# A change to a kernel

A Trainium2 kernel in raw Bass for eight cores. Each change is traced through the code before it is run; then its result is given, and at the end why.

## The inputs

From the reference program:

~~~python
D_MODEL = 2048
BATCH = 2
SEQ = 8192
DEPTH = 1
HEAD_DIM = 64
N_Q_HEADS = 16
N_KV_HEADS = 2
Q_PER_KV = N_Q_HEADS // N_KV_HEADS
ATTN_WIDTH = N_Q_HEADS * HEAD_DIM
KV_WIDTH = N_KV_HEADS * HEAD_DIM
WINDOW = 128
BLOCK = 128
ROPE_THETA = 10000.0
CONV_WIDTH = D_MODEL - ATTN_WIDTH
SHORT_CONV_K = 3
MIX_WIDTH = ATTN_WIDTH + CONV_WIDTH
IN_WIDTH = ATTN_WIDTH + 2 * KV_WIDTH + 3 * CONV_WIDTH
D_FF = 5632
FFN_CONV_K = 3
LN_EPS = 1e-5
DEEPNORM_ALPHA = (2 * DEPTH) ** 0.25
DEEPNORM_BETA = (8 * DEPTH) ** -0.25
NEG_INF = -1e30
def setup_inputs(seed: int = 0) -> dict:
    key = jax.random.key(seed)
    ks = jax.random.split(key, 12)
    f32 = jnp.float32
    x = jax.random.normal(ks[0], (BATCH, SEQ, D_MODEL), f32)
    w_in = jax.random.normal(ks[1], (DEPTH, D_MODEL, IN_WIDTH), f32) * D_MODEL ** -0.5
    attn_sinks = jax.random.normal(ks[2], (DEPTH, N_Q_HEADS), f32) * 0.5
    short_conv_w = jax.random.normal(ks[3], (DEPTH, SHORT_CONV_K, CONV_WIDTH), f32) * SHORT_CONV_K ** -0.5
    w_out = jax.random.normal(ks[4], (DEPTH, MIX_WIDTH, D_MODEL), f32) * (MIX_WIDTH ** -0.5 * DEEPNORM_BETA)
    ln1_g = 1.0 + 0.02 * jax.random.normal(ks[5], (DEPTH, D_MODEL), f32)
    ln1_b = 0.02 * jax.random.normal(ks[6], (DEPTH, D_MODEL), f32)
    ffn_w_up = jax.random.normal(ks[7], (DEPTH, D_MODEL, 2 * D_FF), f32) * D_MODEL ** -0.5
    ffn_conv_w = jax.random.normal(ks[8], (DEPTH, FFN_CONV_K, 2 * D_FF), f32) * FFN_CONV_K ** -0.5
    ffn_w_down = jax.random.normal(ks[9], (DEPTH, D_FF, D_MODEL), f32) * (D_FF ** -0.5 * DEEPNORM_BETA)
    ln2_g = 1.0 + 0.02 * jax.random.normal(ks[10], (DEPTH, D_MODEL), f32)
    ln2_b = 0.02 * jax.random.normal(ks[11], (DEPTH, D_MODEL), f32)
    return {"x": x, "w_in": w_in, "attn_sinks": attn_sinks, "short_conv_w": short_conv_w,
            "w_out": w_out, "ln1_g": ln1_g, "ln1_b": ln1_b, "ffn_w_up": ffn_w_up,
            "ffn_conv_w": ffn_conv_w, "ffn_w_down": ffn_w_down, "ln2_g": ln2_g, "ln2_b": ln2_b}
~~~

## The kernel

This version passes the check below. Parts that the changes do not touch are left out, as marked.

~~~python
import contextlib
import numpy as np
import concourse.bass as bass
import concourse.mybir as mybir
from concourse.bass_utils import run_bass_kernel_spmd
F32 = mybir.dt.float32
BF16 = mybir.dt.bfloat16
U16 = mybir.dt.uint16
ALU = mybir.AluOpType
AF = mybir.ActivationFunctionType
AXX = mybir.AxisListType.X
ALL = (0, 1, 2, 3, 4, 5, 6, 7)
CONV = (0, 1, 2, 3)
SB, PTB, OB = ((4,), (5,)), (6,), (7,)
class Cfg:
    def __init__(self):
        self.D, self.KC, self.F = 2048, 16, 5632
        self.T, self.NU, self.NB = 1024, 2, 8
        self.NW, self.ND = 256, 8
        self.FCH, self.FQ, self.CQ = 44, 4, 11
        self.BATCH, self.SEQ, self.NCORES = 2, 8192, 8
        self.alpha = 2.0 ** 0.25
def tiles(a, b, step):
    out = []
    while a < b:
        n = min(step, b - a)
        out.append((a, n))
        a += n
    return out
class Signal:
    def __init__(self, sem, name, table, step=1):
        self.s, self.name, self.table, self.step, self.n = sem, name, table, step, 0
    def up(self, key=None):
        self.n += self.step
        if key is not None:
            self.table[self.name, key] = self.n
        return self.step
    def at(self, key):
        return self.table.get((self.name, key), self.step)
class Banks:
    def __init__(self, table):
        self.table, self.n, self.uses, self.turn = table, 0, [0] * 8, {}
    def take(self, key, among):
        r = self.turn.get(among, 0)
        self.turn[among] = r + 1
        b = among[r % len(among)]
        k = self.uses[b]
        self.uses[b] += 1
        self.table["bank", key] = (b, k)
        self.table["place", key] = self.n
        self.n += 1
        return b, k
    def of(self, key):
        return self.table.get(("bank", key), (0, 0))
    def place(self, key):
        return self.table.get(("place", key), 0)
def build_program(cfg):
    table = {}
    _build(cfg, table)
    return _build(cfg, table)
def _build(cfg, table):
    c = cfg
    D, KC, T, NU, NB, NW, ND = c.D, c.KC, c.T, c.NU, c.NB, c.NW, c.ND
    FCH, FQ, CQ = c.FCH, c.FQ, c.CQ
    XW = 256 + T
    MW = 2 + T
    HS = 4096
    NHS = 8
    HALO = NB
    nc = bass.Bass("TRN2", target_bir_lowering=False)
    def din(name, shape):
        return nc.dram_tensor(name, list(shape), F32, kind="ExternalInput").ap()
# ... lines 73 to 89 left out
    out_d = nc.dram_tensor("out", [NU, T, D], F32, kind="ExternalOutput").ap()
    RX, M, H, Z, G, RING, CONST = 41024, 32832, 16384, 65536, 16384, NHS * HS, 6144
    ARENA = RX + M + H + Z + G + RING + CONST
    assert ARENA <= 207 * 1024, ARENA
    es = contextlib.ExitStack()
    with es:
        arena = es.enter_context(nc.sbuf_tensor("arena", [128, ARENA // 4], F32))
        ps = es.enter_context(nc.psum_tensor("ps", [128, 8, 512], F32))
        def view(base, dtype, shape):
            esz = 2 if dtype == BF16 else 4
            n = int(np.prod(shape)) * esz
            ap = arena[:, base // 4:(base + n + 3) // 4]
            if dtype != F32:
                ap = ap.bitcast(dtype)
            if len(shape) == 2:
                ap = ap.rearrange("p (a b) -> p a b", a=shape[0])
            elif len(shape) == 3:
                ap = ap.rearrange("p (a b c) -> p a b c", a=shape[0], b=shape[1])
            return ap
        class Alloc:
            def __init__(self, base, size):
                self.cur, self.limit = base, base + size
            def get(self, dtype, shape):
                esz = 2 if dtype == BF16 else 4
                n = (int(np.prod(shape)) * esz + 3) // 4 * 4
                v = view(self.cur, dtype, shape)
                self.cur += n
                assert self.cur <= self.limit, ("region overflow", self.cur - self.limit)
                return v
        base, cur = {}, 0
# ... lines 120 to 123 left out
        x1T = view(base["RX"], BF16, [KC, MW])
        zh = view(base["RX"] + KC * MW * 2, F32, [D])[0:2]
        mixT = view(base["M"], BF16, [KC, MW])
        cosT = view(base["M"], F32, [XW])
        sinT = view(base["M"] + XW * 4, F32, [XW])
        ma = Alloc(base["M"], M)
        ubuf = ma.get(F32, [4, MW])
        acc_a = ma.get(F32, [T])
        acc_g = ma.get(F32, [T])
        hT = [ma.get(BF16, [T]) for _ in range(4)]
        hT += [view(base["H"] + 2 * T * i, BF16, [T]) for i in range(CQ - 4)]
        krot = view(base["H"], BF16, [XW])
        v = view(base["H"] + XW * 2, BF16, [NB + 2, 128])
        swp = [view(base["H"] + 8192 + 2048 * i, F32, [512]) for i in range(2)]
        rt0 = [view(base["H"] + 12288 + 2048 * i, F32, [512]) for i in range(2)]
        xb = [view(base["H"] + 4096 * i, BF16, [D]) for i in range(2)]
        xp = view(base["H"] + 8192, F32, [NB, NW])
        z = view(base["Z"], F32, [NB, D])
        za = Alloc(base["Z"], Z)
        qrot = za.get(BF16, [8, MW])
        assert za.cur <= base["Z"] + 3 * D * 4
        za.cur = base["Z"] + 3 * D * 4
        cs = [za.get(F32, [512]) for _ in range(2)]
        chbuf = [za.get(F32, [T + 4]) for _ in range(2)]
        cacc = [za.get(F32, [MW]) for _ in range(2)]
        prob = [za.get(BF16, [512]) for _ in range(3)]
        pdp = [za.get(BF16, [2, 512]) for _ in range(2)]
        ga = Alloc(base["G"], G)
        ln_g = ga.get(F32, [D])
        ln_b = ga.get(F32, [D])
# ... lines 154 to 168 left out
        rstd = ca.get(F32, [NB + 1])
        HALF = D // 2
# ... lines 171 to 177 left out
        def ring(slot, shape):
            return view(side[slot] if slot in side else base["RING"] + slot * HS, BF16, shape)
        def signal(name, step=1):
            return Signal(es.enter_context(nc.semaphore(name)), name, table, step)
        banks = Banks(table)
        full = [es.enter_context(nc.semaphore("ps_full%d" % b)) for b in range(8)]
        free = [es.enter_context(nc.semaphore("ps_free%d" % b)) for b in range(8)]
# ... lines 185 to 188 left out
        for i, at in enumerate((KC * MW * 2, 0, CQ * NW * 2, 2 * CQ * NW * 2)):
# ... lines 190 to 201 left out
        kept = signal("kept")
        carried = signal("carried")
        tapped = signal("tapped")
        conv_step = signal("conv_step")
        attn_step = signal("attn_step")
        expd = signal("expd")
        ln_step = signal("ln_step")
        sd_ready = signal("sd_ready")
        normed = signal("normed")
        scaled = signal("scaled")
        shifted = signal("shifted")
        x1_row = signal("x1_row")
        x1_halo = signal("x1_halo")
        ffn_step = signal("ffn_step")
        silu_done = signal("silu_done")
        h_done = signal("h_done")
        KT = [[(126, 258), (384, 256), (640, 256), (896, 384)], tiles(256, XW, 512)]
        QT = [[(254, 130), (384, 256), (640, 256), (896, 384)], tiles(256, XW, 512)]
        CT = [tiles(252, XW, 343), tiles(256, XW, 512)]
        BT = [tiles(254, XW, 342), tiles(256, XW, 512)]
        VG = [[(0, 3), (3, 2), (5, 2), (7, 3)], [(2, 4), (6, 4)]]
        FT = tiles(0, MW, 342)
        ROWS = [[HALO] + list(range(NB)), list(range(NB))]
        STEPS = [[(p, i) for p in range(4) for i in range(1 if u == 0 else 2, NB + 2)] for u in range(NU)]
        def queries(i):
            return (0, 2) if i == 1 else (2 + (i - 2) * 128, 128)
        def first_order(u):
            if u == 0:
                head = []
                for t in range(4):
                    head += [("k", 0, t), ("v", 0, t)] + [("q", j, t) for j in range(t)]
                    if t < 3:
                        head += [("q", t, k) for k in range(t + 1)]
            else:
                head = [(name, j, t) for t in range(2) for name, j in (("k", 0), ("v", 0), ("q", 0), ("q", 1))]
            return head + [("q", j, t) for j in range(2 if u else 3, 8) for t in range(len(QT[u]))]
        def conv_order(u):
# ... lines 239 to 254 left out
                s += 1
            return order
        def row_tail(rows, behind):
            order = [(n, r) for n in range(4) for r in rows]
            order += [(n, r) for r in rows[:2] for n in range(4, ND - 1)] + [(ND - 1, r) for r in rows[:2]]
            order += [(n, r) for r in rows[2:len(rows) - behind] for n in range(4, ND)]
            return order + [(n, r) for n in range(4, ND) for r in rows[len(rows) - behind:] if behind]
        def out_order(u):
            rows = ROWS[u]
            order = [("wo", n, r) for n, r in row_tail(rows, 2)]
            after = {}
            for k, r in enumerate(rows):
                after["wo", ND - 1, r] = [("scale", 0, r)]
                if k < len(rows) - 2:
                    after["wo", ND - 1, r] = ([("T", 0, rows[k - 2])] * (k > 1) + [("scale", 0, r)]
                                              + [("cast", 0, rows[k - 1])] * (k > 0))
            after["wo", 4, rows[-1]] = [("T", 0, rows[-4])]
            after["wo", 6, rows[-1]] = [("cast", 0, rows[-3])]
            return [x for item in order for x in [item] + after.get(item, [])]
        def up_order(u):
            order = [("up", 0, 0), ("T", 0, NB - 3), ("cast", 0, NB - 2), ("up", 1, 0), ("up", 0, 1), ("cast", 0, NB - 1),
                     ("up", 1, 1), ("T", 0, NB - 2), ("T", 0, NB - 1), ("up", 0, 2), ("up", 1, 2)]
            return order + [("up", ch, t) for ch in range(2, CQ) for t in range(len(FT))]
        def down_order(u, q):
            if q < FQ - 1:
                return [(n, r) for n in range(ND) for r in range(NB)]
            if u + 1 < NU:
                return row_tail(list(range(NB)), 2)
            order = [(0, r) for r in range(NB)] + [(n, r) for r in range(2) for n in range(1, 4)]
            order += [(n, r) for r in range(2) for n in range(4, ND)]
            return order + [(n, r) for r in range(2, NB) for n in range(1, ND)]
        def rows_of(t):
            t0, n = FT[t]
            return [r for r in range(NB) if 2 + r * 128 < t0 + n and 2 + (r + 1) * 128 > t0]
        def mix_rows(r):
            return (0, 2, 1) if r == HALO else (2 + 128 * r, 128, r + 2)
        def zrow(r):
            return zh if r == HALO else z[:, r, :]
        wplan, wlast, wseq = {}, {}, []
        pos = [0]
        def place(key, src, shape, halves, last_group):
            if halves == 2 and pos[0] % 2:
                pos[0] += 1
            slot = pos[0] % NHS
            pos[0] += halves
            wplan[key] = (slot, shape)
            wseq.append((key, src, [wlast[slot + i] for i in range(halves) if slot + i in wlast]))
            for i in range(halves):
                wlast[slot + i] = last_group
# ... lines 304 to 327 left out
        def landed(eng, key):
            b, k = banks.of(key)
            eng.wait_ge(full[b], k + 1)
            return b
        def taken(eng, key):
            b, k = banks.of(key)
            eng.wait_ge(free[b], k + 1)
        block = es.enter_context(nc.Block())
        @block.tensor
        def _(pe):
            def begin(key, among=ALL):
                b, k = banks.take(key, among)
                if k:
                    pe.wait_ge(free[b], k)
                return b
            def weights(key):
                slot, shape = wplan[key]
                pe.wait_ge(w_in_slot[slot].s, w_in_slot[slot].at(key))
                return ring(slot, shape)
            def chunk(b, w, src, t0, n):
                for kc in range(KC):
                    ins = pe.matmul(ps[:, b, 0:n], w[:, kc, :], src[:, kc, t0:t0 + n], start=(kc == 0), stop=(kc == KC - 1))
                ins.then_inc(full[b], 1)
            def scores(u, s):
                p, i = STEPS[u][s]
                q0, nq = queries(i)
                bs = [begin((u, "S", s, kv), SB[kv]) for kv in range(2)]
                for cj in range(2):
                    for kv in range(2):
# ... lines 357 to 362 left out
                        if cj == 1:
                            ins.then_inc(full[bs[kv]], 1)
            def turned(u, s):
                p, i = STEPS[u][s]
                nq = queries(i)[1]
                b = begin((u, "PT", s), PTB)
                pe.wait_ge(attn_step.s, attn_step.at((u, s, "prob")))
                pT = ps[:, b, :].bitcast(BF16)
                for g in range(4):
                    ins = pe.transpose(pT[:, g * nq:(g + 1) * nq], prob[s % 3][0:nq, g * 128:(g + 1) * 128], ident[0:nq, 0:nq])
                ins.then_inc(full[b], 1)
            def weighted(u, s):
                p, i = STEPS[u][s]
                nq = queries(i)[1]
                b = begin((u, "O", s), OB)
                taken(pe, (u, "PT", s))
                for kv in range(2):
                    p0 = 64 * kv
                    prev = vc[:, p0:p0 + 64] if u and i == 2 else v[:, i - 1, p0:p0 + 64]
                    pe.matmul(ps[p0:p0 + 64, b, 0:2 * nq], v[:, i, p0:p0 + 64], pdp[s % 2][:, 0, 2 * nq * kv:2 * nq * (kv + 1)],
                              start=True, stop=False)
                    ins = pe.matmul(ps[p0:p0 + 64, b, 0:2 * nq], prev, pdp[s % 2][:, 1, 2 * nq * kv:2 * nq * (kv + 1)],
                                    start=False, stop=True)
                ins.then_inc(full[b], 1)
            def row_turned(u, r):
                nr = 2 if r == HALO else 128
                pe.wait_ge(x1_row.s, x1_row.at((u, r)))
                for k in range(2):
                    b = begin((u, "x1T", r, k))
                    pT = ps[:, b, :].bitcast(BF16)
                    for j in range(8):
                        kc = 8 * k + j
                        ins = pe.transpose(pT[:, j * nr:(j + 1) * nr], xb[ROWS[u].index(r) % 2][0:nr, kc * 128:(kc + 1) * 128],
                                           ident[0:nr, 0:nr])
                    ins.then_inc(full[b], 1)
            def up(u, ch, t):
                t0, n = FT[t]
                if ch < 2:
                    if u:
                        pe.wait_ge(x1_halo.s, 1)
                    for r in rows_of(t) + ([] if u else [HALO]):
                        for k in range(2):
                            taken(pe, (u, "x1T", r, k))
                for h in range(2):
                    chunk(begin((u, "up", ch, t, h)), weights((u, "up", ch, h)), x1T, t0, n)
            for u in range(NU):
                for kind, j, t in first_order(u):
                    if kind == "k":
                        for i in range(4):
                            pe.wait_ge(x_in[t][i].s, x_in[t][i].at(u))
                        chunk(begin((u, "k", t)), weights((u, "k")), xT, KT[u][t][0], KT[u][t][1])
                    elif kind == "q":
                        chunk(begin((u, "q", j, t)), weights((u, "q", j)), xT, QT[u][t][0], QT[u][t][1])
                    else:
                        w = weights((u, "v"))
                        if u == 0 and t == 0:
                            pe.wait_ge(set_up.s, set_up.at("xzero"))
                        k0, nk = VG[u][t]
                        b = begin((u, "v", t))
                        for i in range(nk):
                            for kc in range(KC):
                                ins = pe.matmul(ps[:, b, i * 128:(i + 1) * 128], xT[:, kc, (k0 + i) * 128:(k0 + i + 1) * 128],
                                                w[:, kc, :], start=(kc == 0), stop=(kc == KC - 1))
                        ins.then_inc(full[b], 1)
                if u == 0:
                    for i in (4, 5, 6, 7, 8):
                        pe.wait_ge(const_in[i].s, 16)
                ns = len(STEPS[u])
                for kind, a, t in conv_order(u):
# ... lines 432 to 465 left out
                for q in range(FQ):
# ... lines 467 to 484 left out
                    for n, r in down_order(u, q)[NB:]:
                        w = weights((u, "dn", q, n))
                        b = begin((u, "dn", q, n, r))
                        for cq in range(CQ):
                            ins = pe.matmul(ps[:, b, 0:NW], hT[cq][:, r * 128:(r + 1) * 128], w[:, cq, :], start=(cq == 0),
                                            stop=(cq == CQ - 1))
                        ins.then_inc(full[b], 1)
        @block.scalar
        def _(act):
            rope_no = [0]
            def swap(u, name, n):
                k = rope_no[0]
                rope_no[0] += 1
                if k >= 2:
                    act.wait_ge(rot.s, k - 1)
                b = landed(act, (u,) + name)
                for d0, s0 in ((0, 32), (32, 0), (64, 96), (96, 64)):
                    ins = act.activation(out=swp[k % 2][d0:d0 + 32, 0:n], in_=ps[s0:s0 + 32, b, 0:n], func=AF.Copy)
                ins.then_inc(swapped.s, swapped.up((u,) + name))
            def exps(u, s):
                p, i = STEPS[u][s]
# ... lines 506 to 509 left out
                for g in range(4):
# ... lines 511 to 513 left out
                    if cj == 1:
                        ins.then_inc(free[b], 1)
                act.activation(out=aesc[sl][0:nq, :], in_=asc[sl][0:nq, :], func=AF.Exp).then_inc(expd.s, expd.up((u, s)))
            def attn_out(u, s):
                p, i = STEPS[u][s]
                q0, nq = queries(i)
                b = landed(act, (u, "O", s))
                act.activation(out=mixT[:, 2 * p:2 * p + 2, q0:q0 + nq], in_=ps[:, b, 0:2 * nq].rearrange("p (a b) -> p a b", a=2),
                               func=AF.Copy).then_inc(free[b], 1)
            def root(u, key, r):
                nr = 2 if r == HALO else 128
                act.wait_ge(ln_step.s, ln_step.at((key, r, "mv")))
                act.activation(out=rstd[0:nr, r:r + 1], in_=mv[0:nr, r, 1:2], func=AF.Sqrt, bias=eps[0:nr, :]).then_inc(
                    sd_ready.s, sd_ready.up((key, r)))
            def scale(u, key, r):
                nr = 2 if r == HALO else 128
                act.wait_ge(ln_step.s, ln_step.at((key, r, "rs")))
                act.wait_ge(scaled.s, scaled.at((key, r)))
                act.activation(out=zrow(r), in_=zrow(r), func=AF.Copy, scale=rstd[0:nr, r:r + 1]).then_inc(
                    normed.s, normed.up((key, r)))
            def row_cast(u, r):
                k = ROWS[u].index(r)
                nr = 2 if r == HALO else 128
                if k >= 2:
                    landed(act, (u, "x1T", ROWS[u][k - 2], 1))
                act.wait_ge(shifted.s, shifted.at(((u, 1), r)))
                act.activation(out=xb[k % 2][0:nr, :], in_=zrow(r), func=AF.Copy).then_inc(x1_row.s, x1_row.up((u, r)))
            def row_back(u, r):
                for k in range(2):
                    b = landed(act, (u, "x1T", r, k))
                    pT = ps[:, b, :].bitcast(BF16)
                    if r == HALO:
                        ins = act.activation(out=x1T[:, 8 * k:8 * k + 8, 0:2], in_=pT[:, 0:16].rearrange("p (a b) -> p a b", a=8),
                                             func=AF.Copy, scale=flag)
                    else:
                        ins = act.activation(out=x1T[:, 8 * k:8 * k + 8, 2 + 128 * r:130 + 128 * r],
                                             in_=pT[:, 0:1024].rearrange("p (a b) -> p a b", a=8), func=AF.Copy)
                    ins.then_inc(free[b], 1)
            def up(u, ch, t):
                t0, n = FT[t]
                if t == 0 and ch >= 2:
                    act.wait_ge(h_done.s, h_done.at((u, ch - 2)))
                for h in range(2):
                    b = landed(act, (u, "up", ch, t, h))
                    act.activation(out=ubuf[:, 2 * (ch % 2) + h, t0:t0 + n], in_=ps[:, b, 0:n], func=AF.Copy).then_inc(free[b], 1)
                if t == len(FT) - 1:
                    act.wait_ge(ffn_step.s, ffn_step.at((u, ch, 0, 0)))
                    act.activation(out=acc_a, in_=acc_a, func=AF.Silu).then_inc(silu_done.s, silu_done.up((u, ch)))
            act.wait_ge(const_in[3].s, 16)
            act.wait_ge(set_up.s, set_up.at("eps"))
            for u in range(NU):
                for kind, j, t in first_order(u):
# ... lines 566 to 569 left out
                    else:
                        k0, nk = VG[u][t]
                        b = landed(act, (u, "v", t))
                        act.activation(out=v[:, k0:k0 + nk, :], in_=ps[:, b, 0:nk * 128].rearrange("p (a b) -> p a b", a=nk),
                                       func=AF.Copy).then_inc(free[b], 1)
                if u:
                    for i in range(NB):
                        act.wait_ge(out_sent[i].s, out_sent[i].at(u - 1))
                ns = len(STEPS[u])
                for kind, a, t in conv_order(u):
# ... lines 580 to 584 left out
                    elif kind == "C":
                        k = a * len(CT[u]) + t
                        if u and t == 0:
                            if a >= 2:
                                act.wait_ge(conv_step.s, conv_step.at((u, a - 2, 0)))
                            act.activation(out=chbuf[a % 2][:, 2:4], in_=convc[:, a, :], func=AF.Copy).then_inc(
                                carried.s, carried.up((u, a)))
                        if k >= 2:
                            taken(act, (u, "H", (k - 2) // len(CT[u]), (k - 2) % len(CT[u])))
                        b = landed(act, (u, "C", a, t))
                        n = CT[u][t][1]
                        act.activation(out=cs[k % 2][:, 0:n], in_=ps[:, b, 0:n], func=AF.Copy).then_inc(free[b], 1)
                    elif kind == "H" and t == len(CT[u]) - 1:
                        taken(act, (u, "H", a, t))
                        if u:
                            act.wait_ge(carried.s, carried.at((u, a)))
                        else:
                            act.activation(out=convc[:, a, :], in_=chbuf[a % 2][:, T + 2:T + 4], func=AF.Copy).then_inc(
                                kept.s, kept.up(("conv", a)))
                        if a >= 2:
                            taken(act, (u, "B", a - 2, len(BT[u]) - 1))
                        c0 = 2 if u else 0
                        act.activation(out=cacc[a % 2][:, c0:MW], in_=chbuf[a % 2][:, c0 + 2:MW + 2], func=AF.Copy,
                                       scale=scw[:, 3 * a + 2:3 * a + 3]).then_inc(tapped.s, tapped.up((u, a)))
                if u == 0:
                    act.activation(out=kc_, in_=krot[:, (NB + 1) * 128:(NB + 2) * 128], func=AF.Copy)
                    act.activation(out=vc, in_=v[:, NB + 1, :], func=AF.Copy).then_inc(kept.s, kept.up("kv"))
                if u:
                    landed(act, (u, "wo", 0, 0))
                    act.wait_ge(kept.s, kept.at("x1"))
                    act.activation(out=x1T[:, :, 0:2], in_=x1c, func=AF.Copy).then_inc(x1_halo.s, x1_halo.up(u))
                for kind, n, r in out_order(u):
                    if kind == "wo" and n == ND - 1:
                        root(u, (u, 1), r)
                    elif kind == "scale":
                        scale(u, (u, 1), r)
                    elif kind == "cast":
                        row_cast(u, r)
                    elif kind == "T":
                        row_back(u, r)
                for kind, ch, t in up_order(u):
                    if kind == "up":
                        up(u, ch, t)
                    elif kind == "cast":
                        row_cast(u, t)
                    else:
                        row_back(u, t)
                        if u == 0 and t == NB - 1:
                            for k in range(2):
                                taken(act, (u, "x1T", t, k))
                            act.activation(out=x1c, in_=x1T[:, :, T:T + 2], func=AF.Copy).then_inc(kept.s, kept.up("x1"))
                for q in range(1, FQ):
                    for ch in range(q * CQ, (q + 1) * CQ):
                        for t in range(len(FT)):
                            up(u, ch, t)
                for n, r in down_order(u, FQ - 1):
                    if n == ND - 1:
# ... lines 642 to 645 left out
        def _(dve):
            rope_no = [0]
            def rope(u, name, t0, n):
                k = rope_no[0]
                rope_no[0] += 1
                key = (u,) + name
                if k >= 2:
                    dve.wait_ge(rot.s, k - 1)
                dve.wait_ge(swapped.s, swapped.at(key))
                b = banks.of(key)[0]
                dve.tensor_tensor(out=rt0[k % 2][:, 0:n], in0=ps[:, b, 0:n], in1=cosT[:, t0:t0 + n], op=ALU.mult).then_inc(free[b], 1)
                dve.tensor_tensor(out=swp[k % 2][:, 0:n], in0=swp[k % 2][:, 0:n], in1=sinT[:, t0:t0 + n], op=ALU.mult).then_inc(
                    rope_step.s, rope_step.up(key))
            def merged(u, s):
# ... lines 660 to 680 left out
            def probabilities(u, s):
# ... lines 682 to 690 left out
                for g in range(4):
                    pg = prob[s % 3][0:nq, g * 128:(g + 1) * 128]
                    ins = dve.tensor_scalar(out=pg, in0=pg, scalar1=arden[sl][0:nq, g:g + 1], scalar2=None, op0=ALU.mult)
                ins.then_inc(attn_step.s, attn_step.up((u, s, "prob")))
            def split(u, s):
                p, i = STEPS[u][s]
                nq = queries(i)[1]
                b = landed(dve, (u, "PT", s))
                pT = ps[:, b, :].bitcast(BF16)[:, 0:4 * nq].rearrange("p (a b) -> p a b", a=4)
                for k, m in ((0, mTd), (1, mTp)):
                    ins = dve.tensor_tensor(out=pdp[s % 2][:, k, 0:4 * nq].rearrange("p (a b) -> p a b", a=4), in0=pT,
                                            in1=m[:, 128 - nq:128].unsqueeze(1).broadcast_to([128, 4, nq]), op=ALU.mult)
                ins.then_inc(free[b], 1)
            def moments(u, key, r):
                nr = 2 if r == HALO else 128
                dve.wait_ge(ln_step.s, ln_step.at((key, r, "bn", ND - 1)))
                dve.bn_aggr(out=mv[0:nr, r, :], in_=st[0:nr, r, :, :].rearrange("p a b -> p (a b)")).then_inc(
                    ln_step.s, ln_step.up((key, r, "mv")))
            def gain(u, key, r):
                nr = 2 if r == HALO else 128
                dve.wait_ge(ln_step.s, ln_step.at((key, r, "mv")))
                dve.scalar_tensor_tensor(out=zrow(r), in0=zrow(r), scalar=mv[0:nr, r, 0:1], in1=ln_g[0:nr, :], op0=ALU.subtract,
                                         op1=ALU.mult).then_inc(scaled.s, scaled.up((key, r)))
                dve.wait_ge(sd_ready.s, sd_ready.at((key, r)))
                dve.reciprocal(out=rstd[0:nr, r:r + 1], in_=rstd[0:nr, r:r + 1]).then_inc(ln_step.s, ln_step.up((key, r, "rs")))
            def last_row(key, r):
                parts = [z[:, r, h * HALF:(h + 1) * HALF] for h in range(2)]
                dve.wait_ge(ln_step.s, ln_step.at((key, r, "mv")))
                for h in range(2):
                    dve.scalar_tensor_tensor(out=parts[h], in0=parts[h], scalar=mv[:, r, 0:1], in1=ln_g[:, h * HALF:(h + 1) * HALF],
                                             op0=ALU.subtract, op1=ALU.mult).then_inc(scaled.s, scaled.up((key, r, h)))
                dve.wait_ge(sd_ready.s, sd_ready.at((key, r)))
                dve.reciprocal(out=rstd[:, r:r + 1], in_=rstd[:, r:r + 1]).then_inc(ln_step.s, ln_step.up((key, r, "rs")))
                dve.wait_ge(ln_step.s, ln_step.at((key, r, "rs")))
                for h in range(2):
                    dve.wait_ge(scaled.s, scaled.at((key, r, h)))
                    dve.scalar_tensor_tensor(out=parts[h], in0=parts[h], scalar=rstd[:, r:r + 1], in1=ln_b[:, h * HALF:(h + 1) * HALF],
                                             op0=ALU.mult, op1=ALU.add).then_inc(finished.s, finished.up(h))
            def statistics(u, key, r, n, group):
                nr = 2 if r == HALO else 128
                taken(dve, group)
                dve.bn_stats(out=st[0:nr, r, n, :], in_=zrow(r)[:, n * NW:(n + 1) * NW]).then_inc(
                    ln_step.s, ln_step.up((key, r, "bn", n)))
            dve.memset(eps, 1e-5).then_inc(set_up.s, set_up.up("eps"))
            dve.memset(krot[:, 0:126], 0.0)
            dve.memset(xT[:, :, 0:126], 0.0).then_inc(set_up.s, set_up.up("xzero"))
            for u in range(NU):
                for i in range(2):
                    dve.wait_ge(tab_in[i].s, tab_in[i].at(u))
                for kind, j, t in first_order(u):
                    if kind == "k":
# ... lines 742 to 744 left out
                if u == 0:
                    for i in (0, 1, 2, 3, 5):
                        dve.wait_ge(const_in[i].s, 16)
                    dve.tensor_scalar(out=nsink, in0=sinkp, scalar1=-1.0, scalar2=None, op0=ALU.mult).then_inc(set_up.s, set_up.up("nsink"))
                    dve.tensor_scalar(out=negb, in0=flag, scalar1=-1.0, scalar2=1e30, op0=ALU.add, op1=ALU.mult).then_inc(
                        set_up.s, set_up.up("negb"))
                    dve.wait_ge(set_up.s, set_up.at("negb"))
                    dve.tensor_scalar(out=maskF, in0=sel, scalar1=negb, scalar2=None, op0=ALU.mult).then_inc(set_up.s, set_up.up("maskF"))
                dve.wait_ge(set_up.s, set_up.at("maskF"))
                ns = len(STEPS[u])
                for kind, a, t in conv_order(u):
# ... lines 756 to 762 left out
                    elif kind == "H":
# ... lines 764 to 772 left out
                        if t == len(CT[u]) - 1:
                            c0 = 2 if u else 0
                            dve.wait_ge(tapped.s, tapped.at((u, a)))
                            dve.scalar_tensor_tensor(out=ca[:, c0:MW], in0=cb[:, c0 + 1:MW + 1], scalar=scw[:, 3 * a + 1:3 * a + 2],
                                                     in1=ca[:, c0:MW], op0=ALU.mult, op1=ALU.add).then_inc(
                                conv_step.s, conv_step.up((u, a, 1)))
                            dve.wait_ge(conv_step.s, conv_step.at((u, a, 1)))
                            dve.scalar_tensor_tensor(out=ca[:, c0:MW], in0=cb[:, c0:MW], scalar=scw[:, 3 * a:3 * a + 1],
                                                     in1=ca[:, c0:MW], op0=ALU.mult, op1=ALU.add).then_inc(
                                conv_step.s, conv_step.up((u, a, 0)))
                    elif kind == "B":
# ... lines 784 to 787 left out
                        dve.tensor_tensor(out=mixT[:, 8 + a, t0 - 254:t0 - 254 + n], in0=ps[:, b, 0:n],
                                          in1=cacc[a % 2][:, t0 - 254:t0 - 254 + n], op=ALU.mult).then_inc(free[b], 1)
                dve.wait_ge(xp_in.s, xp_in.at(u))
                if u == 0:
# ... lines 792 to 795 left out
                for kind, n, r in out_order(u):
                    if kind != "wo":
                        continue
                    nr = 2 if r == HALO else 128
                    if n and r != HALO:
                        dve.wait_ge(z_in[n].s, z_in[n].at(u))
                    b = landed(dve, (u, "wo", n, r))
                    zs = zrow(r)[:, n * NW:(n + 1) * NW]
                    src = xp[:, r, :] if n == 0 and r != HALO else zs
                    dve.scalar_tensor_tensor(out=zs, in0=src, scalar=c.alpha, in1=ps[0:nr, b, 0:NW], op0=ALU.mult,
                                             op1=ALU.add).then_inc(free[b], 1)
                    statistics(u, key, r, n, (u, "wo", n, r))
                    if n == ND - 1:
                        moments(u, key, r)
                        gain(u, key, r)
                for q in range(FQ):
                    for cq in range(CQ):
                        ch = q * CQ + cq
                        if ch:
                            dve.wait_ge(h_done.s, h_done.at((u, ch - 1)))
                        for h, acc in ((0, acc_a), (1, acc_g)):
                            w0, w1, w2 = (fcw[:, 6 * ch + 3 * h + k:6 * ch + 3 * h + k + 1] for k in range(3))
                            ub = ubuf[:, 2 * (ch % 2) + h, :]
                            for t in range(len(FT)):
                                taken(dve, (u, "up", ch, t, h))
                            dve.tensor_scalar(out=acc, in0=ub[:, 2:2 + T], scalar1=w2, scalar2=None, op0=ALU.mult).then_inc(
                                ffn_step.s, ffn_step.up((u, ch, h, 2)))
                            dve.wait_ge(ffn_step.s, ffn_step.at((u, ch, h, 2)))
                            dve.scalar_tensor_tensor(out=acc, in0=ub[:, 1:1 + T], scalar=w1, in1=acc, op0=ALU.mult,
                                                     op1=ALU.add).then_inc(ffn_step.s, ffn_step.up((u, ch, h, 1)))
                            dve.wait_ge(ffn_step.s, ffn_step.at((u, ch, h, 1)))
                            dve.scalar_tensor_tensor(out=acc, in0=ub[:, 0:T], scalar=w0, in1=acc, op0=ALU.mult,
                                                     op1=ALU.add).then_inc(ffn_step.s, ffn_step.up((u, ch, h, 0)))
                        if q:
                            landed(dve, (u, "dn", q - 1, ND - 1, NB - 1))
                        dve.wait_ge(silu_done.s, silu_done.at((u, ch)))
                        dve.wait_ge(ffn_step.s, ffn_step.at((u, ch, 1, 0)))
                        dve.tensor_tensor(out=hT[cq], in0=acc_a, in1=acc_g, op=ALU.mult).then_inc(h_done.s, h_done.up((u, ch)))
                    if q == FQ - 1:
                        for i in range(2):
                            dve.wait_ge(lnp_in[i].s, lnp_in[i].at((u, 2)))
                    key = (u, 2)
                    for n, r in down_order(u, q):
                        b = landed(dve, (u, "dn", q, n, r))
                        zs = z[:, r, n * NW:(n + 1) * NW]
                        if q == 0:
                            dve.scalar_tensor_tensor(out=zs, in0=zs, scalar=c.alpha, in1=ps[:, b, 0:NW],
                                                     op0=ALU.mult, op1=ALU.add).then_inc(free[b], 1)
                        else:
                            taken(dve, (u, "dn", q - 1, n, r))
                            dve.tensor_tensor(out=zs, in0=zs, in1=ps[:, b, 0:NW], op=ALU.add).then_inc(free[b], 1)
                        if q == FQ - 1:
                            statistics(u, key, r, n, (u, "dn", q, n, r))
                            if n == ND - 1:
# ... lines 850 to 855 left out
        def _(pool):
# ... lines 857 to 859 left out
            def load_x(u, t, i):
                t0, n = KT[u][t]
                s0 = t0 - (256 if u else 126)
                src = (x1_d if u else x0_d)[:, 4 * i:4 * i + 4, s0:s0 + n]
                pool.dma_start(out=xT[:, 4 * i:4 * i + 4, t0:t0 + n], in_=src).then_inc(x_in[t][i].s, x_in[t][i].up(u))
            def load_next():
                key, src, before = wseq[seq[0]]
                seq[0] += 1
                slot, shape = wplan[key]
                for last_group in before:
                    landed(pool, last_group)
                pool.dma_start(out=ring(slot, shape), in_=src).then_inc(w_in_slot[slot].s, w_in_slot[slot].up(key))
            def feed(group):
                while seq[0] < len(wseq) and max([0] + [banks.place(k) for k in wseq[seq[0]][2]]) <= banks.place(group):
                    load_next()
            def rope_sum(u, name, dst, n):
                k = rope_no[0]
                rope_no[0] += 1
                key = (u,) + name
                feed(key)
                pool.wait_ge(rope_step.s, rope_step.at(key))
                taken(pool, key)
                pool.tensor_tensor(out=dst, in0=rt0[k % 2][:, 0:n], in1=swp[k % 2][:, 0:n], op=ALU.add).then_inc(rot.s, rot.up(key))
            def shift(u, key, r, group):
                nr = 2 if r == HALO else 128
                feed(group)
                pool.wait_ge(normed.s, normed.at((key, r)))
                pool.tensor_tensor(out=zrow(r), in0=zrow(r), in1=ln_b[0:nr, :], op=ALU.add).then_inc(shifted.s, shifted.up((key, r)))
            for t, weights_first in enumerate((1, 2, 1, 1)):
                for _ in range(weights_first):
# ... lines 890 to 896 left out
            for u in range(NU):
                if u:
                    for i in range(3):
                        pool.wait_ge(out_sent[i].s, out_sent[i].at(u - 1))
                for kind, j, t in first_order(u):
                    if kind == "k":
                        t0, n = KT[u][t]
                        rope_sum(u, ("k", t), krot[:, t0:t0 + n], n)
                    elif kind == "q":
                        t0, n = QT[u][t]
                        rope_sum(u, ("q", j, t), qrot[:, j, t0 - 254:t0 - 254 + n], n)
                for i in range(2):
                    pool.wait_ge(lnp_in[i].s, lnp_in[i].at((u, 1)))
                for kind, n, r in out_order(u):
                    if kind == "wo" and n == ND - 1:
                        shift(u, (u, 1), r, (u, "wo", 5, NB - 1) if r == NB - 3 else (u, "wo", n, r))
                feed((u, "up", FCH - 1, len(FT) - 1, 1))
                if u + 1 < NU:
                    landed(pool, (u, "up", FCH - 1, len(FT) - 1, 1))
                    for k2 in range(KC // 2):
                        if 2 <= k2 < 6:
                            feed((u, "dn", FQ - 1, k2 - 2, NB - 1))
                        load_x(u + 1, k2 // 4, k2 % 4)
                for i in range(2):
                    pool.wait_ge(lnp_in[i].s, lnp_in[i].at((u, 2)))
                for n, r in down_order(u, FQ - 1):
                    if n == ND - 1 and (u + 1 < NU or r < NB - 1):
                        shift(u, (u, 2), r, (u, "dn", FQ - 1, 5, NB - 1) if r == NB - 3 and u + 1 < NU else (u, "dn", FQ - 1, n, r))
        @block.sync
        def _(sp):
            for u in range(NU):
# ... lines 928 to 938 left out
                if u:
                    for r in range(NB):
                        sp.wait_ge(shifted.s, shifted.at(((u - 1, 2), r)))
                        sp.dma_start(out=out_d[u - 1, r * 128:(r + 1) * 128, :], in_=z[:, r, :]).then_inc(
                            out_sent[r].s, out_sent[r].up(u - 1))
                sp.dma_start(out=ln_g, in_=ln_d[0]).then_inc(lnp_in[0].s, lnp_in[0].up((u, 1)))
                sp.dma_start(out=ln_b, in_=ln_d[1]).then_inc(lnp_in[1].s, lnp_in[1].up((u, 1)))
                x_rows = xtm_d[u].rearrange("(r p) d -> p r d", p=128)
                sp.wait_ge(rot.s, rot.at((u, "q", 7, len(QT[u]) - 1)))
# ... lines 948 to 970 left out
def _win_cols():
    i = np.arange(64)
    cols = [1024 + np.arange(128), 1152 + np.arange(128)]
    for j in range(8):
        cols.append(np.concatenate([j * 64 + i, (j + 8) * 64 + i]))
    for cc in range(8):
        for base in (2304, 3328, 1280):
            cols.append(base + cc * 128 + np.arange(128))
    return cols
def make_in_maps(cfg, x, w_in, attn_sinks, short_conv_w, w_out, ln1_g, ln1_b, ffn_w_up, ffn_conv_w, ffn_w_down,
                 ln2_g, ln2_b):
    c = cfg
    D, KC, T, NU = c.D, c.KC, c.T, c.NU
# ... lines 984 to 1012 left out
    for core in range(c.NCORES):
# ... lines 1014 to 1020 left out
        for u in range(NU):
# ... lines 1022 to 1024 left out
            cosT[u] = np.tile(cs_, (4, 1))
# ... lines 1026 to 1035 left out
def run(cfg, **inputs):
    nc = build_program(cfg)
    in_maps = make_in_maps(cfg, **inputs)
    res = run_bass_kernel_spmd(nc, in_maps, core_ids=list(range(cfg.NCORES)))
    c = cfg
    cps = c.NCORES // c.BATCH
    out = np.zeros((c.BATCH, c.SEQ, c.D), np.float32)
    for core in range(c.NCORES):
        b, r = core // cps, core % cps
        o = np.asarray(res.results[core]["out"]).reshape(c.NU * c.T, c.D)
        out[b, r * c.NU * c.T:(r + 1) * c.NU * c.T] = o
    return out
def kernel(x, w_in, attn_sinks, short_conv_w, w_out, ln1_g, ln1_b, ffn_w_up, ffn_conv_w, ffn_w_down, ln2_g, ln2_b):
    cfg = Cfg()
    return run(cfg, x=x, w_in=w_in, attn_sinks=attn_sinks, short_conv_w=short_conv_w, w_out=w_out, ln1_g=ln1_g,
               ln1_b=ln1_b, ffn_w_up=ffn_w_up, ffn_conv_w=ffn_conv_w, ffn_w_down=ffn_w_down, ln2_g=ln2_g, ln2_b=ln2_b)
~~~

## The check

Each version is built for the chip and then run in the instruction-level simulator with its race detector on. The run must end, and the outputs must be finite and agree with the reference within bounds. A version can fail by a data race, a semaphore race, a deadlock, NaN or inf, wrong values, a read of memory that it has not written, or a refusal by the build. The simulator fills memory that was never written with NaN and refuses most reads of bytes that still belong to an earlier tile.

## Change 1, to the kernel above

~~~diff
--- before.py
+++ after.py
@@ -136,7 +136,7 @@
         v = view(base["H"] + XW * 2, BF16, [NB + 2, 128])
         swp = [view(base["H"] + 8192 + 2048 * i, F32, [512]) for i in range(2)]
         rt0 = [view(base["H"] + 12288 + 2048 * i, F32, [512]) for i in range(2)]
-        xb = [view(base["H"] + 4096 * i, BF16, [D]) for i in range(2)]
+        xb = [view(base["H"] + 4096 * i, BF16, [D]) for i in range(4)]
         xp = view(base["H"] + 8192, F32, [NB, NW])
         z = view(base["Z"], F32, [NB, D])
         za = Alloc(base["Z"], Z)
@@ -211,6 +211,7 @@
         scaled = signal("scaled")
         shifted = signal("shifted")
         x1_row = signal("x1_row")
+        x1_late = signal("x1_late")
         x1_halo = signal("x1_halo")
         ffn_step = signal("ffn_step")
         silu_done = signal("silu_done")
@@ -222,6 +223,7 @@
         VG = [[(0, 3), (3, 2), (5, 2), (7, 3)], [(2, 4), (6, 4)]]
         FT = tiles(0, MW, 342)
         ROWS = [[HALO] + list(range(NB)), list(range(NB))]
+        LATE = (NB - 2, NB - 1)
         STEPS = [[(p, i) for p in range(4) for i in range(1 if u == 0 else 2, NB + 2)] for u in range(NU)]
         def queries(i):
             return (0, 2) if i == 1 else (2 + (i - 2) * 128, 128)
@@ -264,16 +266,15 @@
             order = [("wo", n, r) for n, r in row_tail(rows, 2)]
             after = {}
             for k, r in enumerate(rows):
-                after["wo", ND - 1, r] = [("scale", 0, r)]
                 if k < len(rows) - 2:
-                    after["wo", ND - 1, r] = ([("T", 0, rows[k - 2])] * (k > 1) + [("scale", 0, r)]
+                    after["wo", ND - 1, r] = ([("T", 0, rows[k - 3])] * (k > 2) + [("scale", 0, r)]
                                               + [("cast", 0, rows[k - 1])] * (k > 0))
-            after["wo", 4, rows[-1]] = [("T", 0, rows[-4])]
-            after["wo", 6, rows[-1]] = [("cast", 0, rows[-3])]
+            after["wo", 4, rows[-1]] = [("T", 0, rows[-5])]
+            after["wo", 6, rows[-1]] = [("cast", 0, rows[-3]), ("T", 0, rows[-4])]
             return [x for item in order for x in [item] + after.get(item, [])]
         def up_order(u):
-            order = [("up", 0, 0), ("T", 0, NB - 3), ("cast", 0, NB - 2), ("up", 1, 0), ("up", 0, 1), ("cast", 0, NB - 1),
-                     ("up", 1, 1), ("T", 0, NB - 2), ("T", 0, NB - 1), ("up", 0, 2), ("up", 1, 2)]
+            order = [("up", 0, 0), ("T", 0, NB - 3), ("up", 1, 0), ("T", 0, NB - 2), ("up", 0, 1), ("scale", 0, NB - 2),
+                     ("T", 0, NB - 1), ("up", 1, 1), ("scale", 0, NB - 1), ("up", 0, 2), ("up", 1, 2)]
             return order + [("up", ch, t) for ch in range(2, CQ) for t in range(len(FT))]
         def down_order(u, q):
             if q < FQ - 1:
@@ -386,13 +387,16 @@
                 ins.then_inc(full[b], 1)
             def row_turned(u, r):
                 nr = 2 if r == HALO else 128
-                pe.wait_ge(x1_row.s, x1_row.at((u, r)))
+                if r in LATE:
+                    pe.wait_ge(x1_late.s, x1_late.at((u, r)))
+                else:
+                    pe.wait_ge(x1_row.s, x1_row.at((u, r)))
                 for k in range(2):
                     b = begin((u, "x1T", r, k))
                     pT = ps[:, b, :].bitcast(BF16)
                     for j in range(8):
                         kc = 8 * k + j
-                        ins = pe.transpose(pT[:, j * nr:(j + 1) * nr], xb[ROWS[u].index(r) % 2][0:nr, kc * 128:(kc + 1) * 128],
+                        ins = pe.transpose(pT[:, j * nr:(j + 1) * nr], xb[ROWS[u].index(r) % 4][0:nr, kc * 128:(kc + 1) * 128],
                                            ident[0:nr, 0:nr])
                     ins.then_inc(full[b], 1)
             def up(u, ch, t):
@@ -527,17 +531,22 @@
                     sd_ready.s, sd_ready.up((key, r)))
             def scale(u, key, r):
                 nr = 2 if r == HALO else 128
-                act.wait_ge(ln_step.s, ln_step.at((key, r, "rs")))
-                act.wait_ge(scaled.s, scaled.at((key, r)))
+                if key[1] == 1 and r in LATE:
+                    act.wait_ge(x1_late.s, x1_late.at((u, r)))
+                else:
+                    act.wait_ge(ln_step.s, ln_step.at((key, r, "rs")))
+                    act.wait_ge(scaled.s, scaled.at((key, r)))
                 act.activation(out=zrow(r), in_=zrow(r), func=AF.Copy, scale=rstd[0:nr, r:r + 1]).then_inc(
                     normed.s, normed.up((key, r)))
             def row_cast(u, r):
                 k = ROWS[u].index(r)
                 nr = 2 if r == HALO else 128
-                if k >= 2:
-                    landed(act, (u, "x1T", ROWS[u][k - 2], 1))
+                if k >= 4:
+                    landed(act, (u, "x1T", ROWS[u][k - 4], 1))
+                elif k >= 2:
+                    taken(act, (u, "wo", 0, NB - 1))
                 act.wait_ge(shifted.s, shifted.at(((u, 1), r)))
-                act.activation(out=xb[k % 2][0:nr, :], in_=zrow(r), func=AF.Copy).then_inc(x1_row.s, x1_row.up((u, r)))
+                act.activation(out=xb[k % 4][0:nr, :], in_=zrow(r), func=AF.Copy).then_inc(x1_row.s, x1_row.up((u, r)))
             def row_back(u, r):
                 for k in range(2):
                     b = landed(act, (u, "x1T", r, k))
@@ -625,8 +634,8 @@
                 for kind, ch, t in up_order(u):
                     if kind == "up":
                         up(u, ch, t)
-                    elif kind == "cast":
-                        row_cast(u, t)
+                    elif kind == "scale":
+                        scale(u, (u, 1), t)
                     else:
                         row_back(u, t)
                         if u == 0 and t == NB - 1:
@@ -726,6 +735,13 @@
                     dve.wait_ge(scaled.s, scaled.at((key, r, h)))
                     dve.scalar_tensor_tensor(out=parts[h], in0=parts[h], scalar=rstd[:, r:r + 1], in1=ln_b[:, h * HALF:(h + 1) * HALF],
                                              op0=ALU.mult, op1=ALU.add).then_inc(finished.s, finished.up(h))
+            def late_row(u, key, r):
+                k = ROWS[u].index(r)
+                landed(dve, (u, "x1T", ROWS[u][k - 4], 1))
+                dve.wait_ge(ln_step.s, ln_step.at((key, r, "rs")))
+                dve.wait_ge(scaled.s, scaled.at((key, r)))
+                dve.scalar_tensor_tensor(out=xb[k % 4], in0=zrow(r), scalar=rstd[:, r:r + 1], in1=ln_b, op0=ALU.mult,
+                                         op1=ALU.add).then_inc(x1_late.s, x1_late.up((u, r)))
             def statistics(u, key, r, n, group):
                 nr = 2 if r == HALO else 128
                 taken(dve, group)
@@ -808,6 +824,8 @@
                     if n == ND - 1:
                         moments(u, key, r)
                         gain(u, key, r)
+                        if r in LATE:
+                            late_row(u, key, r)
                 for q in range(FQ):
                     for cq in range(CQ):
                         ch = q * CQ + cq
@@ -834,6 +852,8 @@
                     if q == FQ - 1:
                         for i in range(2):
                             dve.wait_ge(lnp_in[i].s, lnp_in[i].at((u, 2)))
+                    if q == 0:
+                        dve.wait_ge(shifted.s, shifted.at(((u, 1), NB - 1)))
                     key = (u, 2)
                     for n, r in down_order(u, q):
                         b = landed(dve, (u, "dn", q, n, r))
@@ -909,7 +929,10 @@
                     pool.wait_ge(lnp_in[i].s, lnp_in[i].at((u, 1)))
                 for kind, n, r in out_order(u):
                     if kind == "wo" and n == ND - 1:
-                        shift(u, (u, 1), r, (u, "wo", 5, NB - 1) if r == NB - 3 else (u, "wo", n, r))
+                        if r == NB - 3:
+                            shift(u, (u, 1), r, (u, "wo", 5, NB - 1))
+                        else:
+                            shift(u, (u, 1), r, (u, "wo", ND - 1, NB - 1) if r in LATE else (u, "wo", n, r))
                 feed((u, "up", FCH - 1, len(FT) - 1, 1))
                 if u + 1 < NU:
                     landed(pool, (u, "up", FCH - 1, len(FT) - 1, 1))
~~~

### Trace

1. The diff, hunk by hunk.
 - `xb` grows from two to four 4096-byte slots at H+0, 4096, 8192, 12288.
 - A semaphore `x1_late` is added.
 - `LATE = (6, 7)` is added.
 - `out_order` moves the "T" items one row later and drops the scales of rows 6 and 7. `up_order` loses its casts and gains scales of 6 and 7.
 - `row_turned` waits on `x1_late` for late rows and indexes `xb` modulo 4.
 - `scale` waits on `x1_late` for late rows under key (u,1).
 - `row_cast` reuses slots at distance 4, with a new wait for k = 2, 3.
 - ScalarE's `up_order` loop handles "scale".
 - VectorE gains `late_row`, called after `gain`.
 - VectorE waits on `shifted` of row 7 before down group q = 0.
 - Pool's `shift` feeds up to `("wo", 7, 7)` for late rows.

2. Space. Four slots end at 12288 + 4096 = 16384, exactly H. No region grows. One semaphore is added; the full count is not printed, but the printed ones lie far below 256.

3. Do the new slots 2 and 3 trample `xp`, which holds H+8192 to H+16384? VectorE reads `xp` only at n == 0, and `row_tail` puts n = 0 for all rows first. `row_cast` with k = 2, 3 does `taken(act, (u, "wo", 0, NB - 1))`, the increment of the last such read. The earlier `xp` reads are also finished, because each is followed by `taken(dve, group)` in `statistics`. Rows with k = 6, 7 follow these in the same slots. Nor do `swp` and `rt0` clash: `xp` itself was loaded over them after the `rot` wait.

4. Orders at u = 0, rows [8,0,1,2,3,4,5,6,7].
 - After (7,8): scale 8. After (7,0): scale 0, cast 8. After (7,1): scale 1, cast 0. After (7,2): T 8, scale 2, cast 1. After (7,3): T 0, scale 3, cast 2.
 - After (7,4): T 1, scale 4, cast 3. After (7,5): T 2, scale 5, cast 4.
 - After (4,7): T 3. After (6,7): cast 5, T 4. Then T 5, T 6, T 7 in `up_order`.
 - Every row is cast or late once and turned once.
 - At u = 1, rows 0 to 7: T 0 after (7,3), T 1 after (7,4), T 2 after (7,5), then T 3, T 4 and T 5 to T 7 likewise.

5. Slot reuse. At u = 0, row 3 has k = 4 and waits for T of the halo row; row 5 (k = 6) waits for T of row 1. Late row 6 has k = 7, slot 3, and waits `landed` on row 2 (k = 3, slot 3); late row 7 has k = 8, slot 0, and waits on row 3 (k = 4, slot 0). At u = 1 rows 6 and 7 use slots 2 and 3 after rows 2 and 3. The awaited group is half 1, and the Trainium skill's TensorE page has matmuls, of which a transpose is a mode, complete in program order, so half 0 has read too. The earlier ScalarE write to the slot is behind `x1_row`, then the transpose, then `full`.

6. Does `late_row` read `ln_b` before its DMA lands? VectorE's wait for the (u,1) parameters would be in the left-out lines 792–795. A printed chain exists in any case: Pool waits both `lnp_in` entries at (u,1), then shifts row 2, then `shifted` → cast 2 → `x1_row` → T 2 → `full` → `landed(dve, ...)`. The read is ordered. The reload of `ln_b` on the sync queue is left out; any order behind row 7's shift still covers the new read, as `late_row` → `x1_late` → scale → `normed` → shift.

7. Values and operands of `late_row`. It waits on "rs" and on `scaled`, so z holds (z − mean)·g and `rstd` the reciprocal; times `rstd` plus `ln_b` is what the scale, shift and cast gave. All operands start at partition 0 in SBUF, bf16 out. ScalarE then scales z in place only after `x1_late`, which also implies the two waits dropped from its late branch. Nothing writes `rstd[:, r]` again until the second norm.

8. Can ScalarE and VectorE block each other? VectorE's `gain(6)` needs `root(6)`, which ScalarE reaches after cast 5 and T 4. Cast 5 needs shift 5, which needs `feed` up to (wo,5,7) and `normed` 5; neither depends on row 6's gain. T 4 on TensorE needs cast 4. `late_row(7)` needs T 3, issued before (7,6). `root(7)` precedes `up_order` on ScalarE. No cycle.

9. Can Pool starve TensorE of weights? Shift 6 waits for `normed` 6, which ScalarE emits after up(0,1), and that needs the weights of channels 0 and 1 (up(1,0) precedes it). Each up weight is 16·128·2 = 4096 bytes, one slot; wo weights are 16·256·2 = 8192, two slots, so wo 4 to 7 fill the eight slots if the ring is plain there. Their last groups (4,7) to (7,7) are all at or before place (wo,7,7), so `feed` loads channels 0 to 3 before the wait on `normed`. Of these, the changed group buys only channel 3: row 6's old group, (wo,7,6), already admits (4,7) to (6,7). The exact `place` calls are in left-out lines 304–327.

10. Rows needed by the up chunks: columns 0–341 need the halo and rows 0–2; 342–683 rows 2–5; 684–1025 rows 5–7. T 5 comes before up(0,1) and T 7 before up(0,2), on ScalarE as on TensorE if its hidden loop takes "T" and skips "scale" as it must already for `out_order`. `x1c` is still copied after T 7.

11. z in the down phase: the casts of late rows are gone, and their scale and shift now run during the FFN. The new wait on `shifted` at row 7 needs all earlier increments, so every shift is finished before z is rewritten. ScalarE's casts lie before `silu_done`, which VectorE already awaited. Shift 7 needs only scale 7, after up(1,1), so that wait ends.

12. `hT[4..10]` covers H to H+14336, now over all four slots. `hT[4]` is written after `silu_done` of channel 4, which ScalarE issues after landing T 7; all transposes have read by then. For u = 1 the slots are re-entered after that unit's attention and `xp` load.

13. Counters: `x1_late` is raised by VectorE alone, 6 then 7 per unit; `x1_row` keeps the cast order; `normed` and `shifted` keep row order. No wait can be met by a stranger.

14. Weighing: no printed line shows a fault. The riskiest new access is VectorE's write of `xb[k % 4]`, closed by `landed(dve, (u, "x1T", ROWS[u][k - 4], 1))`; next is the new slots over `xp`, closed by the wait on (u,"wo",0,7). The residual doubt lies in the unseen loops. The forecast is a pass.

Verdict before the run: it passes the check (chance of passing: 86 in 100).

### Result

The version passed the check. It also gave the right result on a Trainium2 chip.

## Why change 1 passed

A near version failed with a data race:

~~~text
RaceCondition: Single-core race (core 0)
READ(arena) without proper synchronization with prior op WRITE(arena) which is Pool instruction #119, but this READ is only synchronized with Pool instructions through #114.
Prior Instruction I-33376 :  PL TensorTensor out=[dt.float32@arena_set+34848:[[52768, 128], [1, 2048]]] in=[dt.float32@arena_set+34848:[[52768, 128], [1, 2048]], dt.float32@arena_set+40992:[[52768, 128], [1, 2048]]] op=AluOpType.add  update:S[shifted]++1
[cut]
~~~

From that version to this one:

~~~diff
--- before.py
+++ after.py
@@ -853,4 +853,6 @@
                         for i in range(2):
                             dve.wait_ge(lnp_in[i].s, lnp_in[i].at((u, 2)))
+                    if q == 0:
+                        dve.wait_ge(shifted.s, shifted.at(((u, 1), NB - 1)))
                     key = (u, 2)
                     for n, r in down_order(u, q):
~~~

The place most easily broken is `z` rows 6 and 7. Before the change, ScalarE's `row_cast` waited on `shifted` for them. ScalarE then raised `silu_done`, which VectorE awaits before the first down-projection, so Pool's in-place add was finished before VectorE rewrote `z`.

The change drops those two casts, and `late_row` reads `z` before the scale and the shift. `silu_done` still covers ScalarE's scale, but no longer Pool's shift. What restores the order is `dve.wait_ge(shifted.s, shifted.at(((u, 1), NB - 1)))` under `q == 0`. Row 7's shift is the last of that norm, so its count includes row 6.

The near version lacks only those two lines. Its message names a Pool write that raises `shifted`, at offset 34848, with second input 40992. If regions lie in the order of the `ARENA` sum, Z starts at word 22560, and 34848 − 22560 = 6 · 2048, which is `z` row 6; 40992 is `ln_b`. The reader's line is cut; it is likely the q = 0 accumulation on VectorE.

The deciding rule, from the Trainium skill's architecture page, is that engines run in parallel and synchronise only through semaphores; the code shows which semaphore.

The trace in hindsight. The forecast was right. Step 11 decided it: it names the lost casts, finds scale and shift running during the FFN, and closes the risk with the new wait. 

Step 14 ranked the `xb` slots and `xp` as riskiest, while the near run broke on `z`; step 11 had closed that. Steps 6, 9 and 10 leaned on left-out lines: the reload of `ln_b`, the `place` calls and TensorE's loop. The pass settles those doubts for this version, the ring feed included. What an earlier feed group in `shift` would do is not run.

To carry over. When a change removes an operation that waited on a semaphore, list which later accesses on other engines relied on that wait through a chain, and find the line that now orders each of them.
